# A change to a kernel

A Trainium2 kernel in Tile for eight cores. Each change is traced through the code before it is run; then its result is given, and at the end why.

## The inputs

From the reference program:

~~~python
D_MODEL = 1024
BATCH = 1
SEQ = 128
DEPTH = 2
DEC_BATCH = 1
DEC_SEQ = 1024
PAST_LEN = 128
GRID_W = 64
HEAD_DIM = 64
N_ATT_HEADS = 4
ATT_WIDTH = N_ATT_HEADS * 2 * HEAD_DIM
N_FOURIER_GROUPS = 4
FOURIER_GROUP_DIM = 64
FOURIER_WIDTH = N_FOURIER_GROUPS * FOURIER_GROUP_DIM
N_GMLP_HEADS = 4
GMLP_HEAD_DIM = 64
GMLP_WIDTH = N_GMLP_HEADS * GMLP_HEAD_DIM
CHUNK = 128
MIX_WIDTH = ATT_WIDTH + FOURIER_WIDTH + GMLP_WIDTH
IN_WIDTH = 4 * ATT_WIDTH + 2 * FOURIER_WIDTH + 3 * GMLP_WIDTH
ROPE_THETA = 10000.0
DEEPNORM_ALPHA = (2.0 * DEPTH) ** 0.25
DEEPNORM_BETA = (8.0 * DEPTH) ** -0.25
LN_EPS = 1e-5
RMS_EPS = 1e-5
BLOCK_Q = 128
kernel_name = 'hybrid_diffattn_fnet_gmlp_flow_step'
_drawn_inputs = setup_float32
def setup_float32(seed: int = 0) -> dict:
    key = jax.random.key(0)
    ks = jax.random.split(key, 20)
    f32 = jnp.float32
    def nrm(k, shape, s):
        return jax.random.normal(k, shape, f32) * s
    return {
        'x_prompt': nrm(ks[0], (BATCH, SEQ, D_MODEL), 1.0),
        'x_sample': nrm(ks[1], (DEC_BATCH, DEC_SEQ, D_MODEL), 1.0),
        'c': nrm(ks[2], (DEC_BATCH, D_MODEL), 1.0),
        'cache_k': nrm(ks[3], (DEC_BATCH, DEPTH, N_ATT_HEADS, PAST_LEN, 2 * HEAD_DIM), 1.0),
        'cache_v': nrm(ks[4], (DEC_BATCH, DEPTH, N_ATT_HEADS, PAST_LEN, 2 * HEAD_DIM), 1.0),
        'c_ctx': nrm(ks[5], (D_MODEL,), 1.0),
        'w_ada': nrm(ks[6], (DEPTH, D_MODEL, 3 * D_MODEL), D_MODEL ** -0.5),
        'b_ada': nrm(ks[7], (DEPTH, 3 * D_MODEL), 0.02),
        'w_in': nrm(ks[8], (DEPTH, D_MODEL, IN_WIDTH), D_MODEL ** -0.5),
        'w_out': nrm(ks[9], (DEPTH, MIX_WIDTH, D_MODEL), DEEPNORM_BETA * MIX_WIDTH ** -0.5),
        'lam_q1': nrm(ks[10], (DEPTH, HEAD_DIM), 0.1),
        'lam_k1': nrm(ks[11], (DEPTH, HEAD_DIM), 0.1),
        'lam_q2': nrm(ks[12], (DEPTH, HEAD_DIM), 0.1),
        'lam_k2': nrm(ks[13], (DEPTH, HEAD_DIM), 0.1),
        'subln_w': 1.0 + nrm(ks[14], (DEPTH, 2 * HEAD_DIM), 0.02),
        'fourier_w': nrm(ks[15], (DEPTH, N_FOURIER_GROUPS, FOURIER_GROUP_DIM, FOURIER_GROUP_DIM), FOURIER_GROUP_DIM ** -0.5),
        'gmlp_ws': nrm(ks[16], (DEPTH, N_GMLP_HEADS, CHUNK, CHUNK), CHUNK ** -0.5),
        'gmlp_bs': nrm(ks[17], (DEPTH, N_GMLP_HEADS, CHUNK), 0.02),
        'ln_g': 1.0 + nrm(ks[18], (DEPTH, D_MODEL), 0.02),
        'ln_b': nrm(ks[19], (DEPTH, D_MODEL), 0.02),
    }
def setup_float32(seed=0):
    import zlib
    import numpy as np
    out = dict(_drawn_inputs(seed))
    spreads = {}
    factors = {'cache_k': 6.319,
     'cache_v': 5.984,
     'lam_q1': 8.0,
     'lam_k1': 8.0,
     'lam_q2': 5.034,
     'lam_k2': 4.164,
     'subln_w': 8.0,
     'gmlp_bs': 8.0}
    for name, (base, spread) in spreads.items():
        noise = np.random.default_rng([zlib.crc32(name.encode()), seed]).standard_normal(out[name].shape)
        drawn = base * np.exp(spread * noise) if base else spread * noise
        out[name] = __import__('jax').numpy.asarray(drawn.astype(out[name].dtype))
    for name, factor in factors.items():
        out[name] = (out[name] * factor).astype(out[name].dtype)
    return out
def setup_inputs():
    return {k: jnp.asarray(v).astype(jnp.bfloat16) for k, v in setup_float32(0).items()}
~~~

## The kernel

This version passes the check below. Parts that the changes do not touch are left out, as marked.

~~~python
import math
import numpy as np
import ml_dtypes
import concourse.bass as bass
from concourse import mybir
from concourse.replica_groups import get_cc_xor_peer_info
BF = mybir.dt.bfloat16
F32 = mybir.dt.float32
I32 = mybir.dt.int32
ALU = mybir.AluOpType
ACTF = mybir.ActivationFunctionType
AX = mybir.AxisListType
G8 = [list(range(8))]
SH = ("core_a", "core_b", "hbm")
R = 144
# ... lines 16 to 24 left out
def _consts():
# ... lines 26 to 35 left out
    per = np.zeros((8, 128, 288 + 2048), np.float64)
# ... lines 37 to 56 left out
def op(bank=None, after=(), since=None, cols=None, **alts):
    if "P" in alts and cols is None:
        cols = alts["P"] * 2400.0
    return bank, after, since, alts, cols
class Streams:
# ... lines 62 to 67 left out
    def reset(self, phase=0.0, prio={}):
        self.t = dict.fromkeys("PAVG", 0.0)
        self.ev = {}
        self.streams = []
        self.cur = 0.0
        self.owner = {}
        self.prio = prio
        self.phase = phase
        self.cols = {-1: 3100.0, -2: 3100.0}
        self.bank = dict.fromkeys(("z0", "z1") + self.GROUPS["S0"] + self.GROUPS["S1"], 0.0)
# ... lines 78 to 93 left out
    def spawn(self, gen, name):
        r = next(gen, None)
        if r is not None:
            self.streams.append([gen, self.prio.get(name, 0.0), self.cur, r, name])
    def done(self, name):
        self.ev[name] = self.cur
    def free(self, tile):
        for k in self.owner.pop(id(tile))[0]:
            self.bank[k] = self.cur
    def start(self, ready, after, since):
        ts = [self.ev.get(a) if not isinstance(a, float) else a for a in after]
# ... lines 105 to 114 left out
    def run(self):
        while self.streams:
            best = None
            for i, (g, prio, ready, (kind, after, since, alts, cols), name) in enumerate(self.streams):
                t0 = self.start(ready, after, since)
# ... lines 120 to 122 left out
                if kind:
# ... lines 124 to 126 left out
                    t0, ks = max(t0, f[0]), f[1]
# ... lines 128 to 133 left out
            _, i, e, b, d, ks = best
            st = self.streams[i]
            since, cols = st[3][2], st[3][4]
# ... lines 137 to 153 left out
def kernel(tc, ins, outs):
    nc = tc.nc
    V, S, T, P, Y = nc.vector, nc.scalar, nc.tensor, nc.gpsimd, nc.sync
# ... lines 157 to 159 left out
    with tc.sbuf_pool(name="w", bufs=1) as W, tc.sbuf_pool(name="a", bufs=1) as A, \
# ... lines 161 to 169 left out
        def shaped(a, shape, dt=F32):
            n = math.prod(shape[1:])
            a = (a if dt == F32 else a.bitcast(dt))[0:shape[0], 0:n]
            if len(shape) == 3:
                return a.rearrange("p (a b) -> p a b", a=shape[1])
            if len(shape) == 4:
                return a.rearrange("p (a b c) -> p a b c", a=shape[1], b=shape[2])
            return a
        def zt(shape=None, dt=F32):
            turn[0] ^= 1
            return shaped(bank("z%d" % turn[0]), shape or [128, 512], dt)
        def st():
            turn[1] ^= 1
            return bank("S%d" % turn[1])
        Q = Streams(bank)
        ET = mybir.EngineType
        with tc.manual_schedule(engines={ET.PE, ET.Activation, ET.DVE, ET.SP}):
# ... lines 187 to 227 left out
                t = W.tile([128, 8, 1024], BF, name=f"wout{l}", tag="wout")
# ... lines 229 to 234 left out
            per = W.tile([128, 288 + 2048], BF, name="per")
            per_src = d_per[bass.ds(pid, 1), :, :].rearrange("a p c -> (a p) c")
            ident = com[:, 0:128]
            perm = com[:, 128:256]
            cosT = per[:, 0:128]
            sinT = per[:, 128:256]
# ... lines 241 to 273 left out
            def bm(t, n):
                return t.unsqueeze(1).to_broadcast([t.shape[0], n, t.shape[1]])
# ... lines 276 to 318 left out
            def gather(dst, src, stream, pattern="R p f -> S p R f"):
                with tc.collective(replica_groups=G8, shared_outs=[dst], sems=1, stream=stream) as cc:
                    (recv,) = cc.sems
                    cc.remote_dma_broadcast_einops(dst, src, remote_sem=recv, repeat=pattern)
                    cc.wait_inc(recv, 16, acquire=[dst])
# ... lines 324 to 339 left out
            ld(per[:, 0:288], per_src[:, 0:288], m0i)
            load_win(0, "v", 1024, 512, after=m0i)
            load_win(0, "q", 0, 512)
            v2 = A.tile([34, 128], BF, name="v2")
            P.dma_start(out=v2[0:16, :], in_=ins["ln_g"][:, :].rearrange("l (a b) -> (l a) b", b=128))
            P.dma_start(out=v2[16:32, :], in_=ins["ln_b"][:, :].rearrange("l (a b) -> (l a) b", b=128))
            P.dma_start(out=v2[32:34, :], in_=ins["subln_w"][:, :])
            lamt = A.tile([2, 4, 64], BF, name="lamt")
            for i, n in enumerate(["lam_q1", "lam_k1", "lam_q2", "lam_k2"]):
                P.dma_start(out=lamt[:, i, :], in_=ins[n][:, :])
            ck = A.tile([128, 2, 4, 128], BF, name="ck")
            cv = W.tile([128, 2, 4, 128], BF, name="cv")
            gw = A.tile([128, 2, 4, 128], BF, name="gw")
            wf = A.tile([128, 2, 2, 128], BF, name="wf")
            V.memset(wf[:], 0.0)
            bsT = W.tile([128, 2, 2, R], BF, name="bsT")
            bsf = A.tile([128, 2, 2, 128], BF, name="bsf")
            def load_cache(l):
                ld(out=ck[:, l], in_=ins["cache_k"][0, l].rearrange("h k d -> k h d"))
                ld(out=cv[:, l], in_=ins["cache_v"][0, l].rearrange("h k d -> k h d"))
            load_cache(0)
            def load_small(l):
                ld(out=gw[:, l], in_=ins["gmlp_ws"][l].rearrange("h p q -> p h q"))
                for half in range(2):
                    ld(
                        out=wf[half * 64:half * 64 + 64, l, :, half * 64:half * 64 + 64],
# ... lines 366 to 368 left out
                        in_=ins["gmlp_bs"][l].rearrange("(p h) q -> h p q", h=2)[half].unsqueeze(0).to_broadcast([64, 2, 128]))
            def load_lnp(l):
                g_ = W.tile([128, 1024], BF, name=f"gR{l}", tag="gR")
                b_ = W.tile([128, 1024], BF, name=f"bR{l}", tag="bR")
                ld(out=g_[:], in_=ins["ln_g"][l:l + 1, :].to_broadcast([128, 1024]))
# ... lines 374 to 402 stand in the diff
            lam_init = [0.8 - 0.6 * math.exp(-0.3 * l) for l in range(2)]
            ckT = W.tile([128, 2, 4, 128], BF, name="ckT")
            wsT = W.tile([128, 2, 4, 128], BF, name="wsT")
# ... lines 406 to 415 stand in the diff
                    T.transpose(pp[:, h, :], src[:, h, :], ident)
                (copy or V.tensor_copy)(dst, pp[:])
            qcp = W.tile([128, 4, 32], BF, name="qcp")
            V.memset(qcp[:], 0.0)
            idL = W.tile([128, 2, 128], BF, name="idL")
            qp = W.tile([128, 2, 4, 128], BF, name="qp")
            V.memset(qp[:], 0.0)
            for l in range(2):
# ... lines 424 to 428 left out
                hT = B.tile([128, 8, R], BF, tag="hT", name="hT")
                V.tensor_mul(nc0[:], nc0[:], bl(s1[:, :, 1], 16))
                V.tensor_add(hT[:, :, 128:R], nc0[:], bl(mg[:, 0:8, 1], 16))
                npb = [zt([128, 4, 128], BF) for _ in range(2)]
                for k in range(8):
                    T.transpose(npb[k % 2][:, k // 2, :], nrm[:, k * 128:(k + 1) * 128], ident)
                for k in range(8):
                    src = npb[k % 2][:, k // 2, :]
                    if k % 2 == 0:
                        V.tensor_scalar(hT[:, k, 0:128], src, s1[:, k, 0:1], mg[:, k, 0:1], ALU.mult, ALU.add)
                    else:
                        S.activation(hT[:, k, 0:128], src, ACTF.Identity, bias=mg[:, k, 0:1], scale=s1[:, k, 0:1])
                def proj(ps_ap, wt, col):
                    for k in range(8):
                        T.matmul(ps_ap, wt[:, k, col:col + 128], hT[:, k, :], start=(k == 0), stop=(k == 7))
                def rowproj(ps_ap, wt, c0, n):
                    for k in range(8):
                        T.matmul(ps_ap, hT[:, k, 0:128], wt[:, k, c0:c0 + n], start=(k == 0), stop=(k == 7))
                def ctxproj(ps_ap, wt, col):
                    for k in range(8):
# ... lines 449 to 506 stand in the diff
                    load_win(0, "g", 1536, 512)
                    ld(per[:, 288:], per_src[:, 288:])
                    load_small(0)
                    load_wout(0)
                    gR, bR = load_lnp(0)
                    load_wada(1)
                    for nme, c0, n in (("k", 512, 512), ("v", 1024, 512)):
                        load_win(1, nme, c0, n)
                    load_cache(1)
                    load_small(1)
                    load_win(1, "q", 0, 512)
# ... lines 518 to 544 stand in the diff
                        z = shaped(z_, [128, 2, R])
                        for t in range(2):
                            proj(z[:, t, :], wt, c0 + t * 128)
                        if a is None:
                            e = yield op(A=.3, V=.36)
                            CP[e](uT[:], z)
                            Q.free(z_)
                            Q.done("u")
                            continue
                        yield op(V=.37)
                        zs = B.tile([128, 2, R], F32, tag={"a": "zsa", "b": "zsb", "c": "ksb", "d": "pk"}[tag], name="zs")
                        V.tensor_scalar_max(zs[:], z, -80.0)
                        Q.free(z_)
                        yield op(A=.34)
                        e = B.tile([128, 2, R], F32, tag={"a": "tha", "b": "thb", "c": "qsb", "d": "pv"}[tag], name="th")
                        S.activation(e[:], zs[:], ACTF.Exp, scale=-1.0)
                        yield op(A=.34)
                        S.activation(e[:], e[:], ACTF.Ln, bias=1.0)
                        yield op(A=.34)
                        S.activation(e[:], e[:], ACTF.Exp, scale=-1.0)
                        g = yield op(V=.38, G=.75)
                        EG[g].tensor_tensor(sg[:, a:a + 2, :], zs[:], e[:], ALU.mult)
# ... lines 567 to 573 stand in the diff
                    yield op(V=1.27)
                    ng = B.tile([128, 1], F32, tag="ls_g", name="ng", bufs=8)
                    V.tensor_reduce(ng[:], s[:, 0:1152], axis=AX.X, op=ALU.max, negate=True)
                    yield op(A=1.2, after=[("aT", 0, j0) for j0 in (0, 5) if h == 3])
                    pe = B.tile([128, 1152], BF, tag="ls_p%d%d" % (h % 3, m), name="pe")
                    sm = B.tile([128, 1], F32, tag="ls_m", name="sm", bufs=8)
                    S.activation(pe[:], s[:, 0:1152], ACTF.Exp, bias=ng[:, 0:1], accum_out=sm[:])
                    probs[h, m] = (pe, sm)
                    Q.free(s)
                    Q.done(("p", h, m))
                def flip(h, aT, j0, n):
                    tp = yield op("z", P=.055 * n)
                    tb = tp.bitcast(BF)
                    for j in range(n):
                        T.transpose(tb[:, 128 * j:128 * j + 128], probs[h, 1][0][:, (j0 + j) * 128:(j0 + j + 1) * 128], ident)
                    e = yield op(A=.055 + .106 * n, V=.065 + .067 * n)
                    CP[e](aT[:, j0:j0 + n, :], tb[:, 0:128 * n].rearrange("p (a b) -> p a b", a=n))
                    Q.free(tp)
                    Q.done(("aT", h, j0))
                def weights(s0, s1_, tag, bufs):
# ... lines 594 to 598 left out
                    V.tensor_scalar(d[:], idL[:, l, :], s0[:, 0:1], r1[:, 0:1], ALU.mult, ALU.mult)
                    return d
                def rms(o_ps, s0, tag, bufs):
                    e_ = B.tile([128, 1], F32, tag=tag + "_e", name="e_", bufs=bufs)
                    P.tensor_scalar(e_[:], s0[:], s0[:, 0:1], 128.0 * EPS, ALU.mult, ALU.mult)
# ... lines 604 to 606 left out
                    S.activation(junk[:], o_ps, ACTF.Square, accum_out=ss[:])
                    yield op(A=.19)
                    S.activation(ss[:], ss[:], ACTF.Ln, bias=e_[:, 0:1])
                    yield op(A=.10)
                    S.activation(ss[:], ss[:], ACTF.Exp, scale=-0.5)
                    return ss
                def values(h):
# ... lines 614 to 620 stand in the diff
                    pa, pb = probs[h, 0][0], probs[h, 1][0]
                    yield op(V=.4)
                    V.tensor_scalar_mul(pb[:], pb[:], s1_[:, 0:1])
                    e = yield op(V=.67, G=3.05)
                    EG[e].tensor_tensor(pb[:], pa[:], pb[:], ALU.add)
                    aT = B.tile([128, 9, 128], BF, tag="aT%d" % (h % 2), name="aT")
                    for j0, n in ((0, 5), (5, 4)):
                        Q.spawn(flip(h, aT, j0, n), "flip%d" % h)
                    tp = yield op("z", P=.55, after=[("aT", h, j0) for j0 in (0, 5)] + ["vall"])
                    o = tp[:, 0:128]
                    for j in range(9):
                        rhs = vall[:, j, 128 * h:128 * h + 128] if j < 8 else cv[:, l, h, :]
                        T.matmul(o, aT[:, j, :], rhs, start=(j == 0), stop=(j == 8))
                    Q.done(("av", h))
                    rs = yield from rms(o, s0, "lr", 4)
# ... lines 636 to 638 left out
                    Q.free(tp)
                    tp = yield op("z", P=.06, after=[("sg", h // 2 * 2)])
                    ob = tp.bitcast(BF)[:, 0:128]
                    T.transpose(ob, osb[:], ident)
                    yield op(V=.2)
                    V.scalar_tensor_tensor(mT[:, h, 0:128], ob, subs[:, l:l + 1], sg[:, h, 0:128], ALU.mult, ALU.mult)
                    Q.free(tp)
                    Q.done(("mT", h))
                kcf = B.tile([128, 4, 8, 16], BF, tag="kcf", name="kcf")
# ... lines 648 to 650 left out
                def tr4(src, dst):
                    z_ = yield op("z", P=.3)
                    z = shaped(z_, [128, 4, 128], BF)
                    for t in range(4):
                        T.transpose(z[:, t, :], src[:, t].rearrange("p r i -> p (r i)") if len(src.shape) == 4 else src[:, t], ident)
                    e = yield op(A=.48, V=.35)
                    CP[e](dst, z)
                    Q.free(z_)
                def norm_cols(src, out):
                    t0 = Q.cur
                    yield op(A=.16)
                    hi = B.tile([128, 8, 16], BF, tag="chi", name="chi")
                    S.copy(hi[:], src)
                    yield op(since=t0, G=.38)
                    sq = B.tile([128, 8, 16], BF, tag="csq", name="csq")
                    P.tensor_tensor(sq[:], src, src, ALU.mult)
                    z_ = yield op("z", P=.2, cols=256.0)
                    ps = shaped(z_, [128, 2, 16])
# ... lines 669 to 674 left out
                    Q.free(z_)
                    yield op(G=.16)
                    v_ = B.tile([128, 16], F32, tag="cv_", name="cv_")
                    P.tensor_tensor(v_[:], m[:, 0, :], m[:, 0, :], ALU.mult)
                    yield op(G=.16)
                    P.tensor_tensor(v_[:], m[:, 1, :], v_[:], ALU.subtract)
                    t0 = Q.cur
                    yield op(A=.19)
                    rs = B.tile([128, 16], F32, tag="crs", name="crs")
                    S.activation(rs[:], v_[:], ACTF.Ln, bias=epsT[:, 0:1])
                    yield op(A=.1)
                    S.activation(rs[:], rs[:], ACTF.Exp, scale=-0.5)
                    yield op(since=t0, G=.38)
                    t = B.tile([128, 8, 16], F32, tag="ct", name="ct")
                    P.tensor_tensor(t[:], src, bm(m[:, 0, :], 8), ALU.subtract)
                    yield op(G=.38)
                    P.tensor_tensor(t[:], t[:], bm(rs[:], 8), ALU.mult)
# ... lines 692 to 699 stand in the diff
                    xa = B.tile([128, 8, 16], F32, tag="xa", name="xa")
                    P.tensor_scalar(xa[:], xc[:], ALPHA, 0.0, ALU.mult, ALU.add)
                    pr = []
                    for m in range(2):
                        z = yield op("z", P=.3)
                        ms = slice(64 * m, 64 * m + 64)
                        for h in range(4):
                            T.matmul(z[32 * h:32 * h + 32, 0:128], qcp[ms, h, :],
                                     kcf[ms, h].rearrange("p r i -> p (r i)"), start=True, stop=True,
# ... lines 709 to 711 left out
                        V.tensor_reduce(ng[:], z[:, 0:128], axis=AX.X, op=ALU.max, negate=True)
# ... lines 713 to 715 left out
                        S.activation(pe[:], z[:, 0:128], ACTF.Exp, bias=ng[:, 0:1], accum_out=sm[:])
                        Q.free(z)
                        pr.append((pe, sm))
                    (p0, s0), (p1, s1_) = pr
                    d = yield from weights(s0, s1_, "cw", 1)
                    b3 = yield op("z", P=.12, after=["vc"])
                    T.matmul(b3[:, 0:128], p0[:], ident, start=True, stop=False)
# ... lines 723 to 725 left out
                    CP[e](aTc[:], b3[:, 0:128])
# ... lines 727 to 730 left out
                    rs = yield from rms(b3[:, 128:256], s0, "cr", 1)
# ... lines 732 to 734 left out
                    Q.free(b3)
                    b3 = yield op("z", P=.06, after=[("sg", 0), ("sg", 2)])
# ... lines 737 to 778 left out
                def context_kv():
# ... lines 780 to 786 left out
                def split_rows():
                    yield op(G=.55, after=["fall"])
                    zf_ = B.tile([128, 4, 8, 16], BF, tag="zfc", name="zfc")
                    P.tensor_copy(zf_[:], fall[:, :, 256:320].rearrange("p r (t i) -> p t r i", t=4))
                    z_ = yield op("z", P=.3)
                    zp = shaped(z_, [128, 512], BF)
                    for t in range(4):
                        T.transpose(zp[:, 128 * t:128 * t + 128], zf_[:, t].rearrange("p r i -> p (r i)"), ident)
                    yield op(A=.27)
                    S.copy(vm[:, 4:8, :].rearrange("p a b -> p (a b)"), zp[:, 256:512])
                    Q.done("vm")
                    yield op(A=.27)
                    S.copy(fc[:], zp[:, 0:256])
                    Q.free(z_)
                    Q.done("fc")
                def fourier():
                    s = yield op("z", P=1.75, after=["fall", "per"])
                    for b in range(2):
                        for j in range(8):
                            T.matmul(s[:, 256 * b:256 * b + 256], fall[:, j, 128 * b:128 * b + 128],
                                     per[:, 288 + 256 * j:544 + 256 * j], start=(j == 0), stop=(j == 7))
                    yield op(A=.48)
                    zf = B.tile([128, 2, 2, R], BF, tag="zf", name="zf")
                    S.copy(zf[:, :, :, 0:128], s[:, 0:512].rearrange("p (a b c) -> p a b c", a=2, b=2))
                    Q.free(s)
                    s2 = yield op("z", P=.1, after=["fc", "cw", ("sg", 4)])
                    for b in range(2):
                        T.matmul(s2[:, 32 * b:32 * b + 32], fc[:, 128 * b:128 * b + 128], per[:, 256:288], start=True, stop=True)
                    yield op(V=.13)
                    V.tensor_copy(zf[:, :, :, 128:R], s2[:, 0:64].rearrange("p (a b c) -> p a b c", a=2, b=2))
                    yield op(P=.3)
                    fp = s2[:, 64:64 + 2 * R].rearrange("p (a b) -> p a b", a=2)
                    for b in range(2):
                        for j in range(2):
                            T.matmul(fp[:, b, :], cw[:, l, b, j, :], zf[:, b, j, :], start=(j == 0), stop=(j == 1))
                    yield op(V=.37)
                    V.tensor_mul(mT[:, 4:6, :], fp, sg[:, 4:6, :])
# ... lines 824 to 835 stand in the diff
                    yield op(V=.07)
                    V.tensor_scalar_mul(vs[:], vs[:], 1.0 / 64)
                    t0 = Q.cur
                    yield op(V=.07)
                    vt = B.tile([128, 8], F32, tag="vt", name="vt")
                    V.tensor_mul(vt[:], vs[:], vs[:])
                    yield op(V=.07)
                    V.scalar_tensor_tensor(vt[:], vq[:], 1.0 / 64, vt[:], ALU.mult, ALU.subtract)
                    yield op(A=.19)
                    S.activation(vt[:], vt[:], ACTF.Ln, bias=epsT[:, 0:1])
                    yield op(A=.1)
                    S.activation(vt[:], vt[:], ACTF.Exp, scale=-0.5)
                    vn = B.tile([128, 8, 64], BF, tag="vn", name="vn")
                    vd = B.tile([128, 8, 64], F32, tag="rq2", name="vd")
                    e = yield op(since=t0, V=.6, G=1.0)
                    EG[e].tensor_tensor(vd[:], vm[:], bl(vs[:], 64), ALU.subtract)
                    e = yield op(V=.6, G=1.0)
                    EG[e].tensor_tensor(vn[:], vd[:], bl(vt[:], 64), ALU.mult)
                    z_ = yield op("z", P=.5, after=["ws", "bs"])
                    sp = shaped(z_, [128, 2, R])
                    for h in range(4):
                        o = sp[64 * (h % 2):64 * (h % 2) + 64, h // 2, :]
                        T.matmul(o[:, 0:128], vn[:, h, :], wsT[:, l, h, :], start=True, stop=True)
                        T.matmul(o[:, 128:R], vn[:, 4 + h, :], wsTo[:, l, h, :], start=True, stop=True)
                    yield op(V=.37)
                    gt_ = B.tile([128, 2, R], BF, tag="gt_", name="gt_")
                    V.tensor_add(gt_[:], sp, bsT[:, l])
                    Q.free(z_)
                    e = yield op(V=.2, G=.75, after=["u"])
                    EG[e].tensor_tensor(gt_[:], gt_[:], uT[:], ALU.mult)
                    e = yield op(V=.2, G=.75, after=[("sg", 6)])
                    EG[e].tensor_tensor(mT[:, 6:8, :], gt_[:], sg[:, 6:8, :], ALU.mult)
                    Q.done("mixg")
                def gate_row():
                    gd = B.tile([128, 8, 128], BF, tag="rq1", name="gd")
                    yield op(G=2.8)
                    for k in range(8):
                        P.tensor_scalar(gd[:, k, :], ident, mg[:, 16 + k, 0:1], 1.0, ALU.mult, ALU.mult)
                    for i in range(2):
                        gp = yield op("z", P=.22)
                        T.matmul(gp[:], ones1[:], gd[:, 4 * i:4 * i + 4, :], start=True, stop=True)
                        e = yield op(A=.48, V=.6)
                        CP[e](gB[:, 512 * i:512 * i + 512], gp[:])
                        Q.free(gp)
                    Q.done("gB")
                def params_b():
                    yield op(V=.0, after=["small"])
                    yield from tr4(gw[:, l], wsT[:, l])
                    yield op(A=.12)
                    S.copy(wsTo[:, l], wsT[:, l, :, bass.ds(pidp * 16, 16)])
                    Q.done("ws")
                    yield op(A=.27)
                    S.copy(bsT[:, l, :, 0:128], bsf[:, l])
                    yield op(A=.1)
                    S.copy(bsT[:, l, :, 128:R], bsf[:, l, :, bass.ds(pidp * 16, 16)])
                    Q.done("bs")
                    z_ = yield op("z", P=.3)
                    pp = shaped(z_, [128, 2, 2, 128])
                    for pr in range(2):
                        for j in range(2):
                            T.matmul(pp[:, pr, j, :], com[:, 256 + j * 128:384 + j * 128], wf[:, l, pr, :], start=True, stop=True)
                    e = yield op(A=.48, V=.6)
                    CP[e](cw[:, l], pp)
                    Q.free(z_)
                    Q.done("cw")
                def tail():
                    s = yield op("S", P=1.75, after=["mixf", "mixg", "wout"] + [("p", h, m) for h in range(4) for m in range(2)])
# ... lines 903 to 905 left out
                    for h in range(3):
                        yield op(P=.45, after=[("mT", h)])
# ... lines 908 to 911 left out
                    ts = []
# ... lines 913 to 918 left out
                    sl = [slice(0, 512), slice(512, 1024)]
# ... lines 920 to 934 left out
                    t0 = Q.cur
# ... lines 936 to 951 left out
                    if l == 0:
                        bs = B.tile([128, 2, 6], F32, tag="ln128_b", name="ln128b")
                        for i in range(2):
                            yield op(since=ts[i], V=.6)
                            V.bn_stats(bs[:, i, :], xn[:, sl[i]])
# ... lines 957 to 961 left out
                        S.activation(rs[:], mv[:, 1:2], ACTF.Ln, bias=epsT[:, 0:1])
                        yield op(A=.1)
                        S.activation(rs[:], rs[:], ACTF.Exp, scale=-0.5)
                        n = B.tile([128, 1024], BF, tag="nrm128", name="nrm")
                        t0 = Q.cur
                        for i in range(2):
                            yield op(since=t0, V=.25)
                            V.tensor_scalar(n[:, sl[i]], xn[:, sl[i]], mv[:, 0:1], rs[:, 0:1], ALU.subtract, ALU.mult)
                        xrn.append(n)
                        Q.done("end")
                def keep_warm():
                    while "end" not in Q.ev:
                        z = yield op("z", P=.22)
                        if "end" not in Q.ev:
                            T.matmul(z, onesk[:], wz[:], start=True, stop=True)
                        Q.free(z)
                def prep_next():
                    z_ = yield op("z", P=.3, cols=50.0, after=["wada1"])
                    mp = shaped(z_, [128, 3, 2])
# ... lines 981 to 986 left out
                    Q.free(z_)
                    gather(modg[1][:], m1[:].rearrange("p a b -> p (a b)"), "m")
                def prep_keys():
                    yield op(V=.0, after=["ck1"])
                    yield from tr4(ck[:, 1], ckT[:, 1])
# ... lines 992 to 997 stand in the diff
                for h in range(4):
                    Q.spawn(values(h), "values%d" % h)
                for job in (("wgf", w["gf"], 0, 4, "a"), ("wu", w["u"], 0, None, "a"), ("wg", w["g"], 0, 0, "c"),
                            ("wgm", w["gm"], 0, 6, "b"), ("wg", w["g"], 256, 2, "d")):
                    Q.spawn(gates(job), "gate%s" % job[3])
                for g_ in (context(xc, l == 1), context_kv(), split_rows(), fourier(), gmlp(), gate_row(), params_b(), tail(), keep_warm()) + ((prep_next(), prep_keys()) if l == 0 else ()):
                    Q.spawn(g_, g_.__name__)
# ... lines 1005 to 1011 left out
            xs_all = W.tile([128, 8, 1024], BF, name="xs_all", tag="wkv")
# ... lines 1013 to 1027 left out
~~~

## The check

Each version is built for the chip and then run in the instruction-level simulator with its race detector on. The run must end, and the outputs must be finite and agree with the reference within bounds. A version can fail by a data race, a semaphore race, a deadlock, NaN or inf, wrong values, a read of memory that it has not written, or a refusal by the build. The simulator fills memory that was never written with NaN and refuses most reads of bytes that still belong to an earlier tile. Tile gives a tile its slot at its first write; tiles of one tag take their slots in the order in which the code first writes them, while other ready work may be reordered; a deadlock over slots is found when the kernel is built.

## Change 1, to the kernel above

~~~diff
--- before.py
+++ after.py
@@ -374,29 +374,6 @@
                 ld(out=b_[:], in_=ins["ln_b"][l:l + 1, :].to_broadcast([128, 1024]))
                 return g_, b_
             RL = (("f", 2048), ("m", 2816), ("gf", 2304), ("u", 2560), ("gm", 3072))
-            def params_phases():
-                v2p = zt([128, 34], BF)
-                T.transpose(v2p[:], v2[:], ident[0:34, 0:34])
-                V.tensor_copy(v2T[:], v2p[:])
-                ones2 = A.tile([2, 128], F32, name="ones2")
-                V.memset(ones2[:], 1.0)
-                lp = A.tile([2, 2, 64], F32, name="lp")
-                V.tensor_mul(lp[:], lamt[:, 0::2, :], lamt[:, 1::2, :])
-                ls = A.tile([2, 2], F32, name="ls")
-                V.reduce_sum(ls[:], lp[:], axis=AX.X)
-                S.activation(ls[:], ls[:], ACTF.Exp)
-                yield
-                nl = A.tile([2, 1], F32, name="nl")
-                V.tensor_sub(nl[:], ls[:, 1:2], ls[:, 0:1])
-                i2 = A.tile([2, 2], F32, name="i2")
-                V.tensor_scalar_mul(i2[:], ident[0:2, 0:2], nl[:, 0:1])
-                yield
-                nlp = zt([128, 2])
-                T.matmul(nlp[:], ones2[:], i2[:], start=True, stop=True)
-                for l in range(2):
-                    V.tensor_scalar_add(nlam[:, l:l + 1], nlp[:, l:l + 1], -lam_init[l])
-                    V.tensor_scalar_mul(idL[:, l, :], ident, nlam[:, l:l + 1])
-                    V.tensor_scalar_mul(subs[:, l:l + 1], v2T[:, 32 + l:33 + l], (1.0 - lam_init[l]) * math.sqrt(128.0))
             v2T = A.tile([128, 34], F32, name="v2T")
             nlam = W.tile([128, 2], F32, name="nlam")
             subs = W.tile([128, 2], F32, name="subs")
@@ -406,10 +383,11 @@
             wsTo = W.tile([128, 2, 4, 16], BF, name="wsTo")
             cw = W.tile([128, 2, 2, 2, 128], BF, name="cw")
             pidp = S.partition_id()
-            TIMES = [dict(kall=0., vall=1.5, fall=9.5, per=11., small=15.3, wout=21.5, wada1=26., ck1=32., wgf=0., wu=0., wgm=4.5, wg=8.2),
-                     dict(kall=0., vall=3., fall=6.5, per=0., small=0., wout=0., wgf=0., wu=0., wgm=0., wg=0.)]
-            PRIO = [dict(context=-2.41, context_kv=-2.04, flip0=-2.57, flip1=-2.36, flip2=-2.39, flip3=-2.17, fourier=-2.39, gate0=-2.39, gate2=-1.75, gate4=-2.36, gate6=-2.06, gateNone=-2.58, gate_row=-2.39, gmlp=-2.39, keep_warm=0.25, params_b=-2.39, prep_keys=-1.56, prep_next=0.0, scores0=-2.75, scores1=-2.39, scores2=-2.39, scores3=-2.1, split_rows=-2.39, tail=-2.31, values0=-2.34, values1=-2.39, values2=-2.39, values3=-2.39),
-                    dict(context=-0.48, context_kv=-0.41, flip0=-1.15, flip1=-0.48, flip2=-1.18, flip3=-0.39, fourier=-0.48, gate0=-0.23, gate2=-0.48, gate4=-0.48, gate6=-0.48, gateNone=0.0, gate_row=-0.34, gmlp=-0.48, keep_warm=0.6, params_b=-0.81, scores0=-0.62, scores1=-0.48, scores2=-0.48, scores3=-0.48, split_rows=-0.49, tail=-0.47, values0=-0.48, values1=-0.6, values2=-0.48, values3=-0.63)]
+            TIMES = [dict(wk=0., wv=2., wq=5.3, ckl=6.7, v2=3., wf=8.7, wm=10.3, wgf=15.2, wu=16.8, wgm=21.6, wg=24.8, per=28.1, small=32.4,
+                          wout=38.6, wada1=43., ck1=49.),
+                     dict(wk=0., wv=0., wq=0., wf=0., wm=0., ck0=0., par=0., per=0., small=0., wout=0., wgf=0., wu=0., wgm=0., wg=0.)]
+            PRIO = [dict(k_proj=-4.0, k_send=-4.0, q_proj=-3.5, v_proj=-3.4, f_proj=-3.0, params0=-3., keys0=-3., context=-2.41, context_kv=-2.04, flip0=-2.57, flip1=-2.36, flip2=-2.39, flip3=-2.17, fourier=-2.39, gate0=-2.39, gate2=-1.75, gate4=-2.36, gate6=-2.06, gateNone=-2.58, gate_row=-2.39, gmlp=-2.39, keep_warm=0.25, params_b=-2.39, prep_keys=-1.56, prep_next=0.0, scores0=-2.75, scores1=-2.39, scores2=-2.39, scores3=-2.1, split_rows=-2.39, tail=-2.31, values0=-2.34, values1=-2.39, values2=-2.39, values3=-2.39),
+                    dict(k_proj=-4.0, k_send=-4.0, q_proj=-3.5, v_proj=-3.4, f_proj=-3.0, context=-0.48, context_kv=-0.41, flip0=-1.15, flip1=-0.48, flip2=-1.18, flip3=-0.39, fourier=-0.48, gate0=-0.23, gate2=-0.48, gate4=-0.48, gate6=-0.48, gateNone=0.0, gate_row=-0.34, gmlp=-0.48, keep_warm=0.6, params_b=-0.81, scores0=-0.62, scores1=-0.48, scores2=-0.48, scores3=-0.48, split_rows=-0.49, tail=-0.47, values0=-0.48, values1=-0.6, values2=-0.48, values3=-0.63)]
             def trans4(src, dst, copy=None):
                 pp = zt([128, 4, 128], BF)
                 for h in range(4):
@@ -449,58 +427,146 @@
                         T.matmul(ps_ap, wt[:, k, col:col + 128], hT[:, k, 128:R], start=(k == 0), stop=(k == 7))
                 def two(s, i):
                     return s[:, 512 * i:512 * i + 288].rearrange("p (a b) -> p a b", a=2)
+                Q.reset((.5, 0.)[l], PRIO[l])
                 pk = B.tile([128, 576], BF, tag="pk", name="pk")
-                pp = params_phases() if l == 0 else iter(())
-                s = st()
-                for h in range(4):
-                    proj(two(s, h // 2)[:, h % 2, :], w["k"], h * 128)
+                pv = B.tile([128, 576], BF, tag="pv", name="pv")
+                pf = B.tile([128, 320], BF, tag="pf", name="pf")
+                vm = B.tile([128, 8, 64], BF, tag="vm", name="vm")
                 ksb = B.tile([128, 4, R], BF, tag="ksb", name="ksb")
                 t1 = B.tile([128, 4, 128], BF, tag="rk1", name="rk1")
                 t2 = B.tile([128, 4, 128], BF, tag="rk2", name="rk2")
-                for i in range(2):
-                    S.copy(ksb[:, 2 * i:2 * i + 2, :], two(s, i))
-                sw = [zt([128, 2, 128]) for _ in range(2)]
-                for i in range(2):
-                    sl = slice(2 * i, 2 * i + 2)
-                    T.matmul(sw[i][:], perm, ksb[:, sl, 0:128], start=True, stop=True)
-                    V.tensor_mul(t1[:, sl], ksb[:, sl, 0:128], bm(cosT, 2))
-                    V.tensor_mul(t2[:, sl], sw[i][:], bm(sinT, 2))
-                    V.tensor_add(pk[:, 256 * i:256 * i + 256].rearrange("p (a b) -> p a b", a=2), t1[:, sl], t2[:, sl])
-                S.copy(pk[:, 512:576].rearrange("p (a b) -> p a b", a=4), ksb[:, :, 128:R])
-                kall = W.tile([128, 8, 576], BF, name="kall", tag="kall")
-                gather(kall[:], pk[:], "k")
-                if l == 0:
-                    pass
-                next(pp, None)
-                pv = B.tile([128, 576], BF, tag="pv", name="pv")
-                s = st()
-                rowproj(s[:, 0:512], w["v"], 0, 512)
-                for t in range(4):
-                    ctxproj(s[:, 512 + 16 * t:528 + 16 * t], w["v"], t * 128)
-                S.copy(pv[:, 0:512], s[:, 0:512])
-                V.tensor_copy(pv[:, 512:576], s[:, 512:576])
-                vall = W.tile([128, 8, 576], BF, name="vall", tag="vall")
-                gather(vall[:], pv[:], "v")
-                next(pp, None)
-                s = st()
-                for h in range(4):
-                    proj(two(s, h // 2)[:, h % 2, :], w["q"], h * 128)
                 qsb = B.tile([128, 4, R], BF, tag="qsb", name="qsb")
                 q1 = B.tile([128, 4, 128], F32, tag="rq1", name="rq1")
                 q2 = B.tile([128, 4, 128], F32, tag="rq2", name="rq2")
-                for i in range(2):
-                    S.activation(qsb[:, 2 * i:2 * i + 2, :], two(s, i), ACTF.Copy, scale=0.125)
-                sw = [zt([128, 2, 128]) for _ in range(2)]
-                for i in range(2):
+                kall = W.tile([128, 8, 576], BF, name="kall", tag="kall")
+                vall = W.tile([128, 8, 576], BF, name="vall", tag="vall")
+                fall = W.tile([128, 8, 320], BF, name="fall", tag="fall")
+                def k_proj(i):
+                    z_ = yield op("z", P=1.0, after=["wk"])
+                    z = shaped(z_, [128, 2, R])
                     sl = slice(2 * i, 2 * i + 2)
-                    T.matmul(sw[i][:], perm, qsb[:, sl, 0:128], start=True, stop=True)
-                    V.scalar_tensor_tensor(q1[:, sl, :], two(s, i)[:, :, 0:128], 0.125, bm(cosT, 2), ALU.mult, ALU.mult)
-                    V.tensor_mul(q2[:, sl], sw[i][:], bm(sinT, 2))
+                    for j in range(2):
+                        proj(z[:, j, :], w["k"], (2 * i + j) * 128)
+                    yield op(A=.3)
+                    S.copy(ksb[:, sl, :], z)
+                    Q.free(z_)
+                    t0 = Q.cur
+                    sw_ = yield op("z", P=.12)
+                    sw = shaped(sw_, [128, 2, 128])
+                    T.matmul(sw, perm, ksb[:, sl, 0:128], start=True, stop=True)
+                    ts = Q.cur
+                    yield op(since=t0, V=.2)
+                    V.tensor_mul(t1[:, sl], ksb[:, sl, 0:128], bm(cosT, 2))
+                    yield op(since=ts, V=.34)
+                    V.tensor_mul(t2[:, sl], sw, bm(sinT, 2))
+                    Q.free(sw_)
+                    yield op(V=.2)
+                    V.tensor_add(pk[:, 256 * i:256 * i + 256].rearrange("p (a b) -> p a b", a=2), t1[:, sl], t2[:, sl])
+                    Q.done(("k", i))
+                def k_send():
+                    yield op(A=.15, after=[("k", 0), ("k", 1)])
+                    S.copy(pk[:, 512:576].rearrange("p (a b) -> p a b", a=4), ksb[:, :, 128:R])
+                    gather(kall[:], pk[:], "k")
+                    Q.ev["kall"] = Q.cur + (8., 6.)[l]
+                def q_proj(i):
+                    z_ = yield op("z", P=1.0, after=["wq"])
+                    z = shaped(z_, [128, 2, R])
+                    sl = slice(2 * i, 2 * i + 2)
+                    for j in range(2):
+                        proj(z[:, j, :], w["q"], (2 * i + j) * 128)
+                    t0 = Q.cur
+                    yield op(A=.3)
+                    S.activation(qsb[:, sl, :], z, ACTF.Copy, scale=0.125)
+                    sw_ = yield op("z", P=.12)
+                    sw = shaped(sw_, [128, 2, 128])
+                    T.matmul(sw, perm, qsb[:, sl, 0:128], start=True, stop=True)
+                    ts = Q.cur
+                    yield op(since=t0, V=.34)
+                    V.scalar_tensor_tensor(q1[:, sl, :], z[:, :, 0:128], 0.125, bm(cosT, 2), ALU.mult, ALU.mult)
+                    Q.free(z_)
+                    yield op(since=ts, V=.34)
+                    V.tensor_mul(q2[:, sl], sw, bm(sinT, 2))
+                    Q.free(sw_)
+                    t0 = Q.cur
                     for m in range(2):
                         ms = slice(64 * m, 64 * m + 64)
-                        V.tensor_add(qp[ms, m, sl], q1[ms, sl], q2[ms, sl])
-                next(pp, None)
-                P.tensor_copy(qcp[:, :, 0:16], qsb[:, :, 128:R])
+                        e = yield op(since=t0, V=.34)
+                        EG[e].tensor_tensor(qp[ms, m, sl], q1[ms, sl], q2[ms, sl], ALU.add)
+                    Q.done(("q", i))
+                def v_proj():
+                    z = yield op("z", P=1.75, after=["wv"])
+                    rowproj(z[:, 0:512], w["v"], 0, 512)
+                    t0 = Q.cur
+                    z2 = yield op("z", P=.45, cols=512.)
+                    for t in range(4):
+                        ctxproj(z2[:, 16 * t:16 * t + 16], w["v"], t * 128)
+                    yield op(since=t0, A=.48)
+                    S.copy(pv[:, 0:512], z)
+                    Q.free(z)
+                    yield op(V=.13)
+                    V.tensor_copy(pv[:, 512:576], z2[:, 0:64])
+                    Q.free(z2)
+                    gather(vall[:], pv[:], "v")
+                    Q.ev["vall"] = Q.cur + (10., 6.)[l]
+                def f_proj():
+                    z = yield op("z", P=1.8, after=["wf", "wm"])
+                    rowproj(z[:, 0:256], w["f"], 0, 256)
+                    rowproj(z[:, 256:512], w["m"], 0, 256)
+                    t0 = Q.cur
+                    z2 = yield op("z", P=.45, cols=512.)
+                    for t in range(4):
+                        wt = w["f"] if t < 2 else w["m"]
+                        ctxproj(z2[:, 16 * t:16 * t + 16], wt, (t % 2) * 128)
+                    yield op(since=t0, A=.27)
+                    S.copy(pf[:, 0:256], z[:, 0:256])
+                    yield op(V=.13)
+                    V.tensor_copy(pf[:, 256:320], z2[:, 0:64])
+                    Q.free(z2)
+                    gather(fall[:], pf[:], "f")
+                    Q.ev["fall"] = Q.cur + (10., 7.)[l]
+                    yield op(A=.27)
+                    S.copy(vm[:, 0:4, :].rearrange("p a b -> p (a b)"), z[:, 256:512])
+                    Q.free(z)
+                    Q.done("fvm")
+                def params0():
+                    z_ = yield op("z", P=.06, cols=34., after=["v2"])
+                    v2p = shaped(z_, [128, 34], BF)
+                    T.transpose(v2p, v2[:], ident[0:34, 0:34])
+                    yield op(V=.1)
+                    V.tensor_copy(v2T[:], v2p)
+                    Q.free(z_)
+                    yield op(V=.07)
+                    ones2 = A.tile([2, 128], F32, name="ones2")
+                    V.memset(ones2[:], 1.0)
+                    yield op(V=.15)
+                    lp = A.tile([2, 2, 64], F32, name="lp")
+                    V.tensor_mul(lp[:], lamt[:, 0::2, :], lamt[:, 1::2, :])
+                    yield op(V=.15)
+                    ls = A.tile([2, 2], F32, name="ls")
+                    V.reduce_sum(ls[:], lp[:], axis=AX.X)
+                    yield op(A=.2)
+                    S.activation(ls[:], ls[:], ACTF.Exp)
+                    yield op(V=.07)
+                    nl = A.tile([2, 1], F32, name="nl")
+                    V.tensor_sub(nl[:], ls[:, 1:2], ls[:, 0:1])
+                    yield op(V=.07)
+                    i2 = A.tile([2, 2], F32, name="i2")
+                    V.tensor_scalar_mul(i2[:], ident[0:2, 0:2], nl[:, 0:1])
+                    z_ = yield op("z", P=.06, cols=10.)
+                    T.matmul(z_[:, 0:2], ones2[:], i2[:], start=True, stop=True)
+                    for l_ in range(2):
+                        yield op(V=.07)
+                        V.tensor_scalar_add(nlam[:, l_:l_ + 1], z_[:, l_:l_ + 1], -lam_init[l_])
+                        yield op(V=.22)
+                        V.tensor_scalar_mul(idL[:, l_, :], ident, nlam[:, l_:l_ + 1])
+                        yield op(V=.07)
+                        V.tensor_scalar_mul(subs[:, l_:l_ + 1], v2T[:, 32 + l_:33 + l_], (1.0 - lam_init[l_]) * math.sqrt(128.0))
+                    Q.free(z_)
+                    Q.done("par")
+                def keys0():
+                    yield op(V=.0, after=["ckl"])
+                    yield from tr4(ck[:, 0], ckT[:, 0])
+                    Q.done("ck0")
                 if l == 0:
                     for nme, c0 in RL:
                         load_win(0, nme, c0, 256)
@@ -518,27 +584,12 @@
                     for nme, c0 in RL:
                         load_win(1, nme, c0, 256)
                     load_win(1, "g", 1536, 512)
-                    trans4(ck[:, 0], ckT[:, 0])
-                pf = B.tile([128, 320], BF, tag="pf", name="pf")
-                vm = B.tile([128, 8, 64], BF, tag="vm", name="vm")
-                s = st()
-                rowproj(s[:, 0:256], w["f"], 0, 256)
-                rowproj(s[:, 512:768], w["m"], 0, 256)
-                for t in range(4):
-                    wt = w["f"] if t < 2 else w["m"]
-                    ctxproj(s[:, 1024 + 16 * t:1040 + 16 * t], wt, (t % 2) * 128)
-                S.copy(pf[:, 0:256], s[:, 0:256])
-                V.tensor_copy(pf[:, 256:320], s[:, 1024:1088])
-                S.copy(vm[:, 0:4, :].rearrange("p a b -> p (a b)"), s[:, 512:768])
-                fall = W.tile([128, 8, 320], BF, name="fall", tag="fall")
-                gather(fall[:], pf[:], "f")
                 sg = B.tile([128, 8, R], BF, tag="sg", name="sg")
                 uT = B.tile([128, 2, R], BF, tag="uT", name="uT")
                 mT = B.tile([128, 8, R], BF, tag="mT", name="mT")
                 gB = B.tile([128, 1024], BF, tag="gB", name="gB")
                 CP = {"A": S.copy, "V": V.tensor_copy, "G": P.tensor_copy}
                 EG = {"V": V, "G": P}
-                Q.reset((.5, 0.)[l], PRIO[l])
                 def gates(*jobs):
                     for name, wt, c0, a, tag in jobs:
                         z_ = yield op("z", P=1.0, after=[name])
@@ -567,7 +618,7 @@
                         Q.done(("sg", a))
                 probs = {}
                 def scores(h, m):
-                    s = yield op("S", P=.52, after=["kall"])
+                    s = yield op("S", P=.52, after=["kall", "ck0", ("q", h // 2)])
                     T.matmul(s[:, 1024:1152], qp[:, m, h, :], ckT[:, l, h, :], start=True, stop=True)
                     for j in range(2):
                         T.matmul(s[:, 512 * j:512 * j + 512], qp[:, m, h, :], kall[:, 4 * j:4 * j + 4, 128 * h:128 * h + 128], start=True, stop=True)
@@ -614,7 +665,7 @@
                     yield op(V=.0, after=[("p", h, 0), ("p", h, 1)] + [("av", h - 2)] * (h > 1))
                     s0 = probs[h, 0][1]
                     s1_ = probs[h, 1][1]
-                    yield op(V=.08)
+                    yield op(V=.08, after=["par"])
                     V.reciprocal(s1_[:], s1_[:])
                     yield op(V=.07)
                     V.tensor_scalar(s1_[:], s1_[:], s0[:, 0:1], nlam[:, l:l + 1], ALU.mult, ALU.mult)
@@ -692,8 +743,10 @@
                     out.append(t)
                 xcn = []
                 def context(xc, last):
-                    yield op(V=.35, G=.55, after=["kall"])
-                    V.tensor_copy(kcf[:], kall[:, :, 512:576].rearrange("p r (t i) -> p t r i", t=4))
+                    yield op(G=.18, after=[("q", 0), ("q", 1)])
+                    P.tensor_copy(qcp[:, :, 0:16], qsb[:, :, 128:R])
+                    e = yield op(V=.22, G=.55, after=["kall", "par"])
+                    CP[e](kcf[:], kall[:, :, 512:576].rearrange("p r (t i) -> p t r i", t=4))
                     yield op(G=.55, after=["vall"])
                     P.tensor_copy(zcf[:], vall[:, :, 512:576].rearrange("p r (t i) -> p t r i", t=4))
                     Q.done("zcf")
@@ -824,12 +877,12 @@
                     Q.free(s2)
                     Q.done("mixf")
                 def gmlp():
-                    yield op(A=.5, after=["vm"])
+                    yield op(A=.5, after=["vm", "fvm"])
                     vsq = B.tile([128, 8, 64], F32, tag="rq2", name="vsq")
                     S.activation(vsq[:], vm[:], ACTF.Square)
                     vs = B.tile([128, 8], F32, tag="vs", name="vs")
                     vq = B.tile([128, 8], F32, tag="vq", name="vq")
-                    yield op(since=Q.ev["vm"], V=.6)
+                    yield op(since=max(Q.ev["vm"], Q.ev["fvm"]), V=.6)
                     V.reduce_sum(vs[:], vm[:], axis=AX.X)
                     yield op(V=.6)
                     V.reduce_sum(vq[:], vsq[:], axis=AX.X)
@@ -992,6 +1045,10 @@
                 xrn = []
                 for name, t in TIMES[l].items():
                     Q.ev[name] = t
+                for i in range(2):
+                    Q.spawn(k_proj(i), "k_proj")
+                for g_ in (k_send(), q_proj(0), q_proj(1), v_proj(), f_proj()) + ((params0(), keys0()) if l == 0 else ()):
+                    Q.spawn(g_, g_.__name__)
                 for h in range(4):
                     for m in range(2):
                         Q.spawn(scores(h, m), "scores%d" % h)
~~~

### Trace

1. The hunks, in order.
   - Hunk 1 removes `params_phases` (v2T, nlam, idL, subs).
   - Hunk 2 replaces `TIMES` and `PRIO` with new event names and priorities.
   - Hunk 3 moves `Q.reset` up and turns the k, q, v, f projections, the parameters and the layer 0 key transpose into generators. They use one-bank "z" tiles and the tags pk, pv, pf, vm, ksb, qsb, rk1, rk2, rq1, rq2.
   - Hunk 4 removes the straight-line f/m block and the late reset.
   - Hunks 5 and 6 add the waits "ck0", ("q", h // 2) and "par".
   - Hunk 7 moves the qcp copy into `context`.
   - Hunk 8 makes `gmlp` wait on "fvm".
   - Hunk 9 spawns the new generators.

2. Are the moved names written before they are read? `v2T`, `nlam`, `idL` and `subs` are written in `params0`, which ends with `Q.done("par")`. `values` reads `nlam` after "par", and `subs` later in the same stream. `context` waits for "par" before `weights`. In layer 1, `par=0.` stands in TIMES, and the writes belong to layer 0. `CP` and `EG` are assigned before the spawns, so the closures find them. These reads are covered.

3. Do the shapes fit one bank? `shaped(z_, [128, 2, R])` is 288 fp32, 1152 bytes. In `v_proj` z holds 512 fp32, exactly 2048 bytes, and z2 holds 64. In `f_proj` two groups of 256 columns share z one after the other. The Trainium skill says that a `first_mm` clears the bits of its bank but not the data, so the finished first half survives. Every PSUM operand goes to TensorE, VectorE or ScalarE. The new adds read q1 and q2, and the GpSimd copy reads qsb, all in SBUF. Legal.

4. Does qp receive both operands and all columns? For i = 0, sl = 0:2; for i = 1, sl = 2:4. m = 0 writes partitions 0:64 and m = 1 writes 64:128, as before. `scores(h, m)` waits for ("q", h // 2), so h = 3 waits for ("q", 1). Correct.

5. Tags shared with the gates: gate "c" writes `zs` in ksb and `th` in qsb, gate "d" in pk and pv. Could these come before the old tile's last read? In layer 0, "wg" is 24.8, far later than the projections. In layer 1 it is 0., but gate0 has -0.23 and gate2 -0.48 against -4.0 to -3.4 for the k, q and v projections. The qcp copy of qsb is a GpSimd operation at -0.48, ready once both q halves are done, while gate "c" still has a full projection and a maximum ahead of its first `th` write. No inversion shows there.

6. rq2 is shared by q2 and by `vsq`/`vd` of `gmlp`. `gmlp` waits for "vm", which follows "fall", set 7 or 10 µs after the f gather. By then q2 has been consumed.

7. rq1 is shared by q1 and by `gd` in `gate_row`. Earlier, every q1 access was emitted before the streams began. Now `gate_row` competes with `q_proj`. Its first request is `yield op(G=2.8)` with an empty `after`, so on GpSimd it can start at time 0. The unprinted selection lines are taken in the sense of the printed priorities: earliest start plus priority.

8. Layer 1 by hand, with PE times.
   - k0 runs 0 to 1 (score -4) and k1 1 to 2 (-3). The two swap matmuls end near 2.4.
   - q0 runs 2.4 to 3.4.
   - The next q half would score about 3.4 - 3.5 = -0.1.
   - `gate_row` on GpSimd scores 0 - 0.34 = -0.34 and goes first, so the eight `gd[:, k, :]` writes are emitted here.
   - The first q1 write, `V.scalar_tensor_tensor(q1[:, sl, :], ...)`, is requested only after the q swap matmul, at a score above 0.

   So `gd` takes the rq1 slot before q1, although `q1 = B.tile(...)` stands earlier: the slot goes to the first write.

9. When is `gd` read? `T.matmul(gp[:], ones1[:], gd[...])` is requested after GpSimd time 2.8, at PE time minus 0.34. From PE 3.4 the first one scores about 3.1 and rising. The second q half and its swap (-3.5), v (-3.4) and f (-3.0) all precede it. Gates 2, 4 and 6, at -0.48, also beat -0.34 at equal PE time. The emission order is therefore: write gd, write q1, then read gd.

10. Does that close into a cycle? Pool B's buffer count stands in lines left out; explicit `bufs=8` on small tiles and hand-numbered tags such as `"aT%d" % (h % 2)` point to one slot per tag. With one slot, the VectorE write of q1 must wait until both gp matmuls have read gd. The manual schedule covers DVE and PE, so their order is fixed. The Trainium skill states that the VectorE queue is strict FIFO, so every later DVE operation stands behind that write.

11. What does PE need before it reaches gp? Banks whose emptying comes after the blocked write:
    - two q projections, freed by the STT itself or by the second one;
    - two q swaps, freed by the `q2` multiply;
    - the z2 of v and the z2 of f, freed by V copies;
    - three gates, freed after `V.tensor_scalar_max`.

    That is nine against eight banks, so PE must reuse one that DVE has not released before it issues gp. PE waits for DVE, DVE waits for gd's release, and gd's release waits for gp later on PE. Even with fewer gates ahead, the second gp follows a bank request and a copy that may lie on V behind the same write.

12. Layer 0 shows the same inversion more weakly. `gate_row` scores -2.39 at once. After v and its z2, PE stands near 4.5, where gp scores about 2.1 and q0 5.3 - 3.5 = 1.8, so q0 goes first. Its STT again precedes gp. With fewer pending banks this layer may get through.

13. Weighing: data accesses, shapes and event waits hold. The riskiest place is the rq1 tag: nothing orders `gate_row` after `q_proj`, and the priorities place q1's write between gd's write and gd's reads. The forecast is a slot deadlock found at build. The doubt left is in the hidden selection lines and the pool's buffer count.

Verdict before the run: it deadlocks (chance of passing: 27 in 100).

### Result

The version deadlocked.

~~~text
concourse.bass_interp.DeadlockException: Deadlock detected!
Tile rq1_303 (needed by I-471, InstTensorScalarPtr from kernel.py::485) is waiting for a slot of tag 'rq1' (without tag= or offset=, a tile's tag is its name) of pool 't' (bufs=1); all of that tag's slots are held by gd_372.
Tile kall_1312 (needed by I-1392, InstRemoteDMABroadcastHostgenTriggerAnt from kernel.py::320) is waiting for a slot of tag 'kall' (without tag= or offset=, a tile's tag is its name) of pool 'w' (bufs=1); all of that tag's slots are held by kall_305.
Tile wqg1_348 (needed by I-349, InstDMACopy from kernel.py::192) is waiting for a slot of tag 'wqg' of pool 'w' (bufs=1); all of that tag's slots are held by wqg0_239.
If the tiles on a line above must be live at the same time, raise bufs= for their tag or give some of them another tag.
Core 0, ins I-350, InstDMACopy from kernel.py::192 deadlocked waiting for instruction I-349, InstDMACopy from kernel.py::192 to start in instruction I-350
Core 0, ins I-352, InstDMACopy from kernel.py::192 deadlocked waiting for instruction I-350, InstDMACopy from kernel.py::192 to start in instruction I-352
Core 0, ins I-360, InstDMACopy from kernel.py::192 deadlocked waiting for instruction I-358, InstDMACopy from concourse/kernel
~~~

## Trying a fix

Steps 7 and 12 found it: rq1_303 (q1), wanted by I-471, waits for gd_372. kall_305 beside it, against the waiting kall_1312, places this in layer 0, which step 12 thought might pass. `gate_row` has to wait for both q halves; this needs no space.

~~~diff
--- before.py
+++ after.py
@@ -922,5 +922,5 @@
                 def gate_row():
                     gd = B.tile([128, 8, 128], BF, tag="rq1", name="gd")
-                    yield op(G=2.8)
+                    yield op(G=2.8, after=[("q", 0), ("q", 1)])
                     for k in range(8):
                         P.tensor_scalar(gd[:, k, :], ident, mg[:, 16 + k, 0:1], 1.0, ALU.mult, ALU.mult)
~~~

`Q.done(("q", i))` follows the last add that reads q1, so every q1 access is emitted before the first `gd` write, in both layers. The slot then passes one way. The wait cannot close a loop, since `q_proj` needs nothing of `gate_row`. The risk is a second inversion at ksb, qsb, pk, pv or rq2, or one in left-out lines that the first deadlock hid; the priorities speak against it at the printed places. Chance of passing: 80 in 100.

The patched version passed the check.

The run confirms that the one wait in `gate_row` removes the deadlock for the check; the patched version was not run on a chip. It cures the fault. What it gives up is the freedom to write `gd` on GpSimd before both q halves are done. The tags ksb, qsb, pk, pv and rq2 still rest on estimated times and priorities, and `gates` and `gmlp` would be the places for further waits.

## Why change 1 failed

By the check's rule a slot goes to the tile that is written first, so the place of `q1 = B.tile(...)` in the code reserves nothing. With one slot, the tile written second waits for the last read of the first, so that read must be reachable without the second tile's write. Here `gd` was written first and `q1` waited for it. Before the change the q block was emitted ahead of `Q.reset` and of every spawn, and that protected `rq1`. The waits on `kall` and `wqg` are likely consequences.

On a chip. The build stops while the instructions are being ordered, so no program exists and nothing reaches a chip.

The trace in hindsight. Steps 7 and 10, with the order that step 12 gives for layer 0, decided it. The message settles the doubt over the buffer count with "bufs=1". Step 12 is wrong in "this layer may get through": the wait arose in layer 0. Step 8's scores for layer 1 rest on the unprinted selection lines, and the message does not test them.

Step 11's "nine against eight banks" counts layer 1 in step 9's order. It does not describe the wait in layer 0, where the gates' weights are timed from 15.2 on. The cycle needs only one PE instruction ahead of a gp matmul that waits, directly or through another engine, for DVE work behind the write of `q1`. The printed part of the message does not name that instruction.

Step 6 does not establish "By then q2 has been consumed": it rests on estimated times, and "vm" and "fvm" order nothing against q. Step 5 likewise compared only estimated times and priorities. The patched version leaves both places as they were and passed, so the order that the streams produced there held in this run; no printed event guarantees it after a change of `TIMES` or `PRIO`.

To carry over. When straight-line code becomes a stream ordered by priorities, list each tag whose slots its tiles share with other streams, and check that the last use of the tile that holds a slot can be reached without the first write of the tile that waits for it. An event that puts the one before the other guarantees this; estimated times and priorities may also give a safe order, but do not guarantee it.
